# A change to a kernel

A Trainium2 kernel in Tile. Each change is traced through the code before it is run; then its result is given, and at the end why.

## The inputs

From the reference program:

~~~python
D_MODEL = 1024
BATCH = 1
SEQ = 1024
DEPTH = 1
DEC_BATCH = 8
DEC_SEQ = 1
PAST_LEN = 2048
PAGE_SIZE = 128
HEAD_DIM = 64
HEADS_PER_GROUP = 4
DIL_GROUPS = ((128, 1), (512, 4), (2048, 16))
N_ATTN_HEADS = HEADS_PER_GROUP * len(DIL_GROUPS)
QKV_W = N_ATTN_HEADS * HEAD_DIM
ATTN_OUT = HEADS_PER_GROUP * HEAD_DIM
Q_BLOCK = 128
NUM_BUCKETS = 32
MAX_DISTANCE = 2048
D_INNER = 2 * D_MODEL
SSD_HEAD_DIM = 64
SSD_HEADS = D_INNER // SSD_HEAD_DIM
SSD_GROUPS = 8
D_STATE = 128
D_CONV = 4
CONV_DIM = D_INNER + 2 * SSD_GROUPS * D_STATE
SSD_CHUNK = 128
D_FF = 4 * D_MODEL
EPS = 1e-6
N_IN = 3 * QKV_W + D_INNER + CONV_DIM + SSD_HEADS + 2 * D_MODEL
kernel_name = 'hybrid_dilated_attn_ssd_decoder_step'
~~~

The reference program's inputs, by name, type and shape:

~~~text
x_prompt: float32 [1, 1024, 1024]
x_sample: float32 [8, 1, 1024]
cache_kv_g0: float32 [1, 8, 128, 2, 4, 64]
cache_kv_g1: float32 [1, 8, 512, 2, 4, 64]
cache_kv_g2: float32 [1, 8, 2048, 2, 4, 64]
state_ssm: float32 [1, 8, 32, 64, 128]
state_conv: float32 [1, 8, 3, 4096]
c_prompt: float32 [1, 1024]
c_sample: float32 [8, 1024]
rel_bias: float32 [32, 12]
w_ada: float32 [1, 1024, 6144]
b_ada: float32 [1, 6144]
norm1_g: float32 [1, 1024]
norm2_g: float32 [1, 1024]
w_in: float32 [1, 1024, 10528]
conv_w: float32 [1, 4, 4096]
conv_b: float32 [1, 4096]
dt_bias: float32 [1, 32]
a_log: float32 [1, 32]
d_skip: float32 [1, 32]
ssd_norm_g: float32 [1, 2048]
w_o_attn: float32 [1, 256, 1024]
w_o_ssd: float32 [1, 2048, 1024]
w_out: float32 [1, 1024, 1024]
w_up: float32 [1, 1024, 4096]
w_down: float32 [1, 4096, 1024]
final_g: float32 [1024]
~~~

## The kernel

This version passes the check below. Parts that the changes do not touch are left out, as marked.

~~~python
import math
from contextlib import ExitStack
import concourse.bass as bass
import concourse.tile as tile
from concourse import mybir
F32 = mybir.dt.float32
F32R = mybir.dt.float32r
I32 = mybir.dt.int32
AF = mybir.ActivationFunctionType
OP = mybir.AluOpType
AX = mybir.AxisListType
PSUM = bass.MemoryType.PSUM
DRAM = bass.MemoryType.DRAM
D = 1024
S = 1024
NB = 8
NT = S + NB
CH = [(0, 384), (384, 384), (768, 264)]
GROUPS = [(128, 1), (512, 4), (2048, 16)]
EPS = 1e-6
# ... lines 21 to 23 left out
R_BADA, R_N1, R_N2, R_CB, R_SG = 0, 48, 56, 64, 96
def dap(src, offset, ap):
    return bass.AP(tensor=src.tensor, offset=src.offset + offset, ap=ap)
# ... lines 27 to 31 left out
def _trunk(ctx, tc, nc, I, O):
    V, A, P, T = nc.vector, nc.scalar, nc.gpsimd, nc.tensor
    dma = nc.sync.dma_start
    ctx.enter_context(tc.manual_schedule(engines={mybir.EngineType.PE}))
    consts = ctx.enter_context(tc.tile_pool(name="consts", bufs=1))
    dram = ctx.enter_context(tc.tile_pool(name="dram", bufs=1, space=DRAM))
    psum = ctx.enter_context(tc.tile_pool(name="psum", bufs=1, space=PSUM))
    wp = ctx.enter_context(tc.tile_pool(name="wp", bufs=1))
# ... lines 40 to 42 left out
    def ps_():
        return psum.tile([128, 512], F32, name="ps", tag="ps", bufs=5)
# ... lines 45 to 49 left out
    w_in, w_ada, w_oa, w_os, w_out, w_up, w_dn = (
        I[n].rearrange("o a b -> (o a) b") for n in
        ('w_in', 'w_ada', 'w_o_attn', 'w_o_ssd', 'w_out', 'w_up', 'w_down'))
    lastw = [None]
    raws = [(wp, 3)]
    def load_raw(src, r0, kt, c0, n, pool=None, bufs=None):
        if not pool:
            raws.append(raws.pop(0))
            pool, bufs = raws[-1]
        raw = pool.tile([128, 512], F32, name="wraw", tag="wraw", bufs=bufs)
        raw = raw[:, :kt * n].rearrange("p (a b) -> p a b", a=kt)
        cols = src.shape[1]
        lastw[0] = dma(raw, dap(src, r0 * cols + c0, [[cols, 128], [128 * cols, kt], [1, n]]))
        return raw
    def load_w(src, r0, kt, c0, n, side=False, into=None, raw=None):
        if raw is None:
            raw = load_raw(src, r0, kt, c0, n)
        if into:
            hi, lo = into
        elif side:
            hi = wp.tile([128, 256], F32R, name="shi", tag="shi", bufs=2)
            lo = wp.tile([128, 256], F32R, name="slo", tag="slo", bufs=2)
        else:
            hi = wp.tile([128, 512], F32R, name="whi", tag="whi", bufs=4)
            lo = wp.tile([128, 512], F32R, name="wlo", tag="wlo", bufs=4)
        hi, lo = (x[:, :kt * n].rearrange("p (a b) -> p a b", a=kt) for x in (hi, lo))
        A.copy(hi, raw)
        P.tensor_tensor(lo, raw, hi, op=OP.subtract)
        return hi, lo
    class Dense:
        def __init__(self, src, r0, c0, n, x, evac, pre=None, halo=0):
            self.a = (src, r0, c0, n, x, evac, pre)
            self.halo = halo
            self.units = self.raw = None
# ... lines 84 to 89 left out
        def load(self, into=None, kt=4):
            if self.units is None:
                self.fetch(kt)
                src, r0, c0, n, *_ = self.a
                self.units = [None] * self.nk
                for i, raw in enumerate(self.raw):
                    k = i * self.kt
                    u = min(self.kt, self.nk - k)
                    hi, lo = load_w(src, 0, u, c0, n, into=into[i] if into else None, raw=raw)
                    self.units[k:k + u] = [(hi[:, i, :], lo[:, i, :]) for i in range(u)]
        def steps(self):
            src, r0, c0, n, x, evac, pre = self.a
            if pre:
                pre()
            xh, xl = x if isinstance(x, tuple) else x()
            nk = len(xh)
            for ci, (t0, nt) in enumerate(CH):
                idle = 0
                while gated[0] and live[ci // 2] >= CKB[ci // 2] - 1 and idle < 20:
                    clock[0] += 1
                    idle = 0 if pump(2) else idle + 1
                ps = ps_mm()
                m = nt + (self.halo if ci else 0)
                for k in range(nk):
                    wh, wl = self.units[k]
                    a, b = xh[k][ci], xl[k][ci]
                    T.matmul(ps[:n, :m], wh, a, start=(k == 0), stop=False)
                    T.matmul(ps[:n, :m], wh, b, start=False, stop=False)
                    T.matmul(ps[:n, :m], wl, a, start=False, stop=(k == nk - 1))
                evac(ci, t0, nt, ps)
                yield
    sides = []
    live = [0, 0]
    gated = [0]
    clock = [0]
    def rest(n):
        t = clock[0] + n
        while clock[0] < t:
            yield 'wait'
    def pump(n):
        done = 0
        while n > 0:
            for g in list(sides):
                r = next(g, 'end')
                if r == 'end':
                    sides.remove(g)
                if r != 'wait':
                    break
            else:
                return done
            n -= 1
            done += 1
        return done
    def drain():
        while sides:
            clock[0] += 1
            pump(2)
    nxt = []
    def run(jobs, pace=0.0, after=None, ahead=1):
        credit = 0.0
        jobs = list(jobs)
        for i, job in enumerate(jobs):
            job.load()
            if i + 1 < len(jobs):
                jobs[i + 1].load()
            elif after is not None:
                after.load()
            for j in jobs[i + 2:i + 1 + ahead]:
                j.fetch()
            for _ in job.steps():
                clock[0] += 1
                credit += pace
                k = int(credit)
                credit -= k
                pump(k)
    cst = consts.tile([128, 257], F32, name="cst")
    dma(cst, I['c_masks'])
    ident, tri, ones = cst[:, :128], cst[:, 128:256], cst[:, 256:]
    vecT = consts.tile([128, 112], F32, name="vecT")
# ... lines 169 to 176 stand in the diff
    dcy = consts.tile([128, 8, 32], F32, name="dcy")
# ... lines 178 to 183 stand in the diff
    ac_d = dram.tile([2, 32, 1024], F32, name="ac_d")
    HALO = 4
    hx_ = h_tiles(HALO)
    hh, hl = hx_
    h_ = tuple([[t[:, HALO if ci else 0:] for ci, t in enumerate(r)] for r in x] for x in hx_)
    def rsqrt_cols(y, v, t):
        V.tensor_scalar(y.bitcast(I32), v.bitcast(I32), -0.5, 1597463007.0, op0=OP.mult, op1=OP.add)
        for _ in range(3):
            V.tensor_tensor(t, v, y, op=OP.mult)
# ... lines 193 to 241 stand in the diff
            T.matmul(ps[:, i:i + 1], sq[:, i * 128:(i + 1) * 128], ones, start=True, stop=True)
        r = pool.tile([128, 3, 3], F32, name="rstd", tag="rstd", bufs=2)
# ... lines 244 to 342 stand in the diff
        return ckp.tile([128, (384, 264)[k]], dt, name="ck", tag=f"ck{k}", bufs=CKB[k])
    def abig():
        return at.tile([128, NT], F32, name="big", tag="big", bufs=12)
    def bias_side():
        relb = dp.tile([33, 12], F32, name="relb")
        V.memset(relb, -1e30)
        dma(relb[:32], I['rel_bias'])
        ohs = []
        for g in range(3):
            ohs.append(dp.tile([33, 384], F32, name="oh", tag="oh", bufs=2))
            dma(ohs[g], I['c_onehot'][:, g, :])
        yield from rest(2)
        for g in range(3):
            oh = ohs[g]
            for h in range(4 * g, 4 * g + 4):
                ps = ps_()
                T.matmul(ps[:, :384], relb[:, h:h + 1].to_broadcast([33, 128]), oh, start=True, stop=True)
                st = dp.tile([128, 384], F32, name="rep", tag="oh2", bufs=2)
                V.tensor_copy(st, ps[:, :384])
                dma(rep_d[h], st)
                if h % 2:
                    yield from rest(1)
    def attn_jobs(u, tiles):
        g, t = divmod(u, 2)
        dil = GROUPS[g][1]
        jobs = []
        for w, c in enumerate((Q_C, K_C, V_C)):
            def pre():
                tiles.append(qk[u % 2].tile([128, NT], F32, name="big", tag="big", bufs=3))
            def evac(ci, t0, nt, ps, w=w):
                dst = tiles[w]
                n = min(S, t0 + nt) - t0
                i0 = t0 // dil
                o = dst[:, :S].rearrange("p (r i) -> p i r", r=dil)[:, i0:i0 + n // dil, :]
                i = ps[:, :n].rearrange("p (i r) -> p i r", r=dil)
                if w == 0:
                    A.mul(o, i, 0.125)
                elif w == 1:
                    A.copy(o, i)
                else:
                    V.tensor_copy(o, i)
                if nt > n:
                    if w == 0:
                        V.tensor_scalar(dst[:, S:], ps[:, n:nt], 0.125, None, op0=OP.mult)
                    else:
                        V.tensor_copy(dst[:, S:], ps[:, n:nt])
                    if w == 2:
                        tiles.append('made')
            jobs.append(Dense(w_in, 0, c + g * 256 + t * 128, 128, h_, evac, pre=pre))
        return jobs
    def attn_side(u, tiles):
        while len(tiles) < 4:
            yield 'wait'
        g, t = divmod(u, 2)
        win, dil = GROUPS[g]
        off = min(win, 2048)
        qt, kt, vt = tiles[:3]
        ko = O[f'kv_g{g}_prompt']
        bias = at.tile([128, 2, 256], F32, name="bias", tag="bias", bufs=2)
        h0 = 4 * g + 2 * t
        if g < 2:
            dma(bias, dap(rep_d, h0 * 128 * 384 + 127, [[383, 128], [128 * 384, 2], [1, 256]]))
        else:
            V.memset(bias, -1e30)
            for r in range(2):
                dma(bias[r * 64:(r + 1) * 64, :, r * 64:(r + 1) * 64],
                    dap(rep_d, h0 * 128 * 384 + 255, [[383, 64], [128 * 384, 2], [1, 64]]))
# ... lines 410 to 414 left out
        def tok(j):
            kout = j == 7 if g == 0 else (j % 2 == 1 if g == 1 else True)
            kv = vtok[j] = at.tile([128, 2, 128], F32, name="kv", tag="kv", bufs=5)
            ps = ps_()
            T.transpose(ps[:, 128:256], vt[:, j * 128:(j + 1) * 128], ident)
            if not kout:
                A.copy(kv[:, 1, :], ps[:, 128:256])
# ... lines 422 to 432 left out
        def scores(j):
            nk = 128 * len(kbs[j])
            b0 = 128 if (g < 2 and nk == 128) else 0
            st = sts[j] = at.tile([128, 2, 256], F32, name="st", tag="st", bufs=4)
# ... lines 437 to 448 left out
            for hb in range(2):
                A.activation(st[:, hb, :nk], st[:, hb, :nk], AF.Exp, bias=nm[:, hb:hb + 1],
                             accum_out=lm[:, hb:hb + 1])
        def turn(j):
            ps = ps_()
            n = len(kbs[j])
            for kb in range(n):
                for hb in range(2):
                    i = 2 * kb + hb
                    T.transpose(ps[:, i * 128:(i + 1) * 128], sts[j][:, hb, kb * 128:(kb + 1) * 128], ident)
            pt = pts[j] = at.tile([128, 4, 128], F32, name="pt", tag="pt", bufs=2)
            (A.copy if j % 2 else V.tensor_copy)(pt.rearrange("p a b -> p (a b)")[:, :256 * n], ps[:, :256 * n])
        def values(j):
            ps = ps_()
# ... lines 463 to 470 left out
            base = u * NT * 132
            if g == 0:
                dma(dap(att_d, base + j * 128 * 132, [[132, 128], [1, 132]]), o)
            elif g == 1:
                dma(dap(att_d, base + ((j // 2) + (j % 2) * 512) * 132, [[4 * 132, 128], [1, 132]]), o)
            else:
                for r in range(2):
                    dma(dap(att_d, base + (2 * j + r) * 132, [[16 * 132, 64], [1, 132]]),
                        o[r * 64:(r + 1) * 64])
        yield from rest(1)
        for j in range(11):
            if j < 8:
                scores(j)
                tok(j)
            if j == 0:
                row = at.tile([8, 3, 128], F32, name="row", tag="row", bufs=1)
                ps = ps_()
                for w in range(3):
                    T.transpose(ps[:8, w * 128:(w + 1) * 128], tiles[w][:, S:], ident)
                V.tensor_copy(row.rearrange("p k c -> p (k c)"), ps[:8, :384])
                dma(dap(qkv_d, g * 8 * 768 + t * 128, [[768, 8], [256, 3], [1, 128]]), row)
                dma(dap(O[f'kv_g{g}_sample'], (off - 1) * 512 + t * 128, [[off * 512, 8], [256, 2], [1, 128]]),
                    row[:, 1:3, :])
                rowed.add(u)
            if 2 <= j < 10:
                turn(j - 2)
            if j >= 3:
                values(j - 3)
            yield from rest(1)
    rowed = set()
    def decode_attn(g):
        while 2 * g + 1 not in rowed:
            yield 'wait'
        yield from rest(1)
        win, dil = GROUPS[g]
        off = min(win, 2048)
        cache = I[f'cache_kv_g{g}']
        row = dc.tile([8, 3, 256], F32, name="row", tag="row", bufs=1)
        dma(row.rearrange("p k c -> p (k c)"), qkv_d[g])
        bd = dc.tile([8, 4, 129], F32, name="bd", tag="bd", bufs=1)
        dma(bd, dap(rep_d, g * 4 * 128 * 384 + 127, [[384, 8], [128 * 384, 4], [1, 129]]))
        sc = dc.tile([128, 4, 8], F32, name="sc", tag="sc", bufs=1)
        for b in range(8):
            qb = dc.tile([128, 256], F32, name="qb", tag="qb", bufs=2)
            dma(qb, dap(qkv_d, (g * 8 + b) * 768, [[0, 128], [1, 256]]))
            kc = dc.tile([128, 256], F32, name="kc", tag="kc", bufs=4)
            dma(kc, dap(cache, b * off * 512, [[dil * 512, 128], [1, 256]]))
            P.tensor_tensor(kc, kc, qb, op=OP.mult)
            V.tensor_reduce(sc[:, :, b], kc.rearrange("p (h d) -> p h d", h=4), axis=AX.X, op=OP.add)
            if b % 2:
                yield from rest(1)
        yield from rest(2)
# ... lines 523 to 527 left out
        ps = ps_()
# ... lines 529 to 535 left out
        V.tensor_reduce(mx, sm, axis=AX.X, op=OP.max)
        V.tensor_copy(so_[:, :, 130:132], mx.rearrange("p (t h) -> p t h", t=2))
        V.tensor_scalar(sn[:, 4:8], mx, -1.0, None, op0=OP.mult)
        for h in range(4):
            A.activation(sm[:, h, :], sm[:, h, :], AF.Exp, bias=sn[:, 4 + h:5 + h],
                         accum_out=so_[:, h // 2, 128 + h % 2:129 + h % 2])
        yield from rest(3)
        ps = ps_()
# ... lines 544 to 570 left out
        ps = ps_()
# ... lines 572 to 579 left out
    def dt_side(dp):
        raw = dtraw
# ... lines 582 to 589 left out
        ps = ps_()
# ... lines 591 to 595 left out
        pv = ps[:, :288].rearrange("p (c h) -> p c h", h=32)
# ... lines 597 to 604 left out
        V.tensor_scalar(t, u, 2.0, None, op0=OP.add)
        V.reciprocal(t, t)
        V.tensor_tensor(t, t, u, op=OP.mult)
        V.tensor_tensor(t2, t, t, op=OP.mult)
# ... lines 609 to 611 left out
        V.scalar_tensor_tensor(p, p, 1.0, t, op0=OP.add, op1=OP.mult)
        V.tensor_scalar(x, x, 0.0, None, op0=OP.max)
        V.scalar_tensor_tensor(dtk, p, 2.0, x, op0=OP.mult, op1=OP.add)
# ... lines 615 to 640 left out
        ps = ps_()
# ... lines 642 to 648 left out
        ps = ps_()
# ... lines 650 to 659 left out
    def z_jobs(gi, tl):
        jobs = []
        for t in range(2):
            tl['z'].append([None] * 3)
            def evac(ci, t0, nt, ps, t=t):
                dst = tl['z'][t][ci] = ck(nt, 1)
                th = sa.tile([128, 384], F32, name="th", tag="th", bufs=2)
# ... lines 667 to 671 left out
    def x_jobs(gi, tl):
        chans = [gi * 256, gi * 256 + 128, 2048 + gi * 128, 3072 + gi * 128]
        st = {}
        def fin():
            pt = ps_()
# ... lines 677 to 686 left out
        for i, ch in enumerate(chans):
            f = ch // 128
            tl['x'].append([None] * 3)
            def evac(ci, t0, nt, ps, i=i, f=f):
                n = min(S, t0 + nt) - t0
                w = [cwT[:, k, f:f + 1] for k in range(4)]
                bias = vecT[:, R_CB + f:R_CB + f + 1]
# ... lines 694 to 701 left out
                if nt > n:
                    V.scalar_tensor_tensor(acc[:, n:nt], ps[:, x0 + n:x0 + nt], w[3], cvs[:, f, :],
                                           op0=OP.mult, op1=OP.add)
                    if i == 0:
                        st['last'] = sa.tile([128, 4, 11], F32, name="last", tag="last", bufs=2)
                    A.copy(st['last'][:, i, :], ps[:, x0 + n - 3:x0 + nt])
                th = sa.tile([128, 384], F32, name="th", tag="th", bufs=2)
# ... lines 709 to 715 left out
    def ssd_sides(gi, tl):
# ... lines 717 to 721 left out
        def decode():
            while tl['nx'] < 12:
                yield 'wait'
# ... lines 725 to 727 left out
            rb = sa.tile([11, 256], F32, name="rb", tag="tail", bufs=2)[:8].rearrange("p (k n) -> p k n", k=2)
# ... lines 729 to 734 left out
            def load(bh):
                if bh > 3:
                    return
                bc = sd.tile([128, 2, 2, 128], F32, name="bc", tag="bc", bufs=2)
                dma(bc, dap(bc_d, gi * 2048 + bh * 256, [[0, 128], [1024, 2], [128, 2], [1, 128]]))
                hs_ = []
                for t in range(2):
                    r0 = bh * 2 * 262144 + (4 * gi + 2 * t) * 8192
                    hst = sd.tile([128, 2, 128], F32, name="hst", tag="hst", bufs=3)
                    dma(hst, dap(ws, r0, [[128, 128], [262144, 2], [1, 128]]))
                    hs_.append((r0, hst))
                got[bh] = bc, hs_
# ... lines 747 to 767 left out
        A_, S_ = {}, {}
        D_ = {}
        def load(c):
            if c > 7:
                return
            ar = D_[c] = sd.tile([128, 4, 128], F32, name="ar", tag="ar", bufs=3)
            dma(ar, dap(ac_d, 4 * gi * 1024 + c * 128, [[0, 128], [1024, 4], [1, 128]]))
        def prep(c):
# ... lines 776 to 782 left out
            pt = ps_()
# ... lines 784 to 797 left out
            for h in range(4):
                A.activation(ar[:, h, :], ar[:, h, :], AF.Relu, bias=acs[:, c, 4 * gi + h:4 * gi + h + 1],
                             scale=-1.0)
# ... lines 801 to 803 left out
        def state(c):
# ... lines 805 to 807 left out
            st = S_[c] = sd.tile([128, 256], F32, name="state", tag="state", bufs=3)
# ... lines 809 to 859 left out
        def project():
# ... lines 861 to 866 left out
            for f in range(8):
                fetch(f + 1)
                hi, lo = w[f]
# ... lines 870 to 883 left out
        def chunks():
            while gi and tls[gi - 1]['c'] < 8:
                yield 'wait'
            for c in range(3):
                load(c)
            while tl['nx'] < 12:
                yield 'wait'
# ... lines 891 to 911 left out
            A.copy(fin, ps[:, :256].rearrange("p (t n) -> p t n", t=2))
            dma(dap(O['ssm_prompt'], 4 * gi * 8192, [[128, 128], [16384, 2], [1, 128]]), fin)
            yield
        def finish_():
            for ci in range(3):
                while tl['c'] < min(8, 3 * ci + 3) or tl['nz'] < 6 or (ci == 2 and not tl['dec']):
                    yield 'wait'
                yield from rest(1)
                sums(ci)
                yield from rest(2)
                rstd(ci)
                yield from rest(2)
# ... lines 924 to 926 left out
        return [finish_(), chunks(), decode()]
    def finish(gens):
        idle = 0
        while any(g in sides for g in gens):
            clock[0] += 1
            idle = 0 if pump(2) else idle + 1
            assert idle < 50
# ... lines 934 to 953 stand in the diff
    finish(ats[:5])
    qk_cm[0].__exit__(None, None, None)
    ck_cm = tc.tile_pool(name="ck", bufs=1)
    ckp = ck_cm.__enter__()
    sa_cm = tc.tile_pool(name="sa", bufs=1)
    sa = sa_cm.__enter__()
    cvs = sa.tile([128, 32, 8], F32, name="cvs")
    def conv_side():
        scv = I['state_conv'].rearrange("l b k c -> (l b k) c")
        cs = []
        for f in range(0, 32, 3):
            n = min(3, 32 - f)
            cs.append(ck())
            dma(cs[-1][:24, :n * 128], scv[:, f * 128:(f + n) * 128])
        yield
        yield from rest(1)
        for f0 in (0, 16):
            ps = ps_()
            for i in range(16):
                f = f0 + i
                T.transpose(ps[:, i * 24:(i + 1) * 24], cs[f // 3][:24, (f % 3) * 128:(f % 3) * 128 + 128],
                            ident[:24, :24])
            pv = ps[:, :384].rearrange("p (i b k) -> p i k b", i=16, k=3)
            fs = slice(f0, f0 + 16)
            c, t = (sa.tile([128, 384], F32, name="th", tag="th", bufs=2)[:, :128]
                    .rearrange("p (i b) -> p i b", i=16) for _ in range(2))
# ... lines 980 to 990 left out
    run(x_jobs(0, tls[0]), after=zj0[0], pace=4)
# ... lines 992 to 1007 left out
    run(main, pace=4.0)
    tas = {}
    def ga_job(f):
        def ev(ci, t0, nt, ps):
            t = tas[f, ci] = ck(nt, 1)
            A.activation(t[:, :nt], ps[:, :nt], AF.Tanh, scale=0.5)
        return Dense(w_in, 0, GA_C + f * 128, 128, h_, ev)
    def gs_job(f):
        def ev(ci, t0, nt, ps):
            t = ck(nt)
            A.activation(t[:, :nt], ps[:, :nt], AF.Tanh, scale=0.5)
            s = sacc[f][:, t0:t0 + nt]
            V.scalar_tensor_tensor(s, t[:, :nt], 1.0, s, op0=OP.add, op1=OP.mult)
        return Dense(w_in, 0, GS_C + f * 128, 128, h_, ev)
    gs = [gs_job(f) for f in range(8)]
    run([ga_job(f) for f in range(8)], pace=4, after=gs[0])
    gated[0] = 0
    drain()
    sd_cm.__exit__(None, None, None)
    sa_cm.__exit__(None, None, None)
    mg_cm = tc.tile_pool(name="mg", bufs=1)
    mg = mg_cm.__enter__()
    A2 = A1
    V.tensor_scalar(A2, mod[:, 32:40, :], 1.0, None, op0=OP.add)
    V.tensor_tensor(A2, A2, vecT[:, R_N2:R_N2 + 8, None].to_broadcast([128, 8, 9]), op=OP.mult)
    V.tensor_scalar(mod[:, 16:24, :], mod[:, 16:24, :], 0.5, None, op0=OP.mult)
    ath = [mg.tile([128, NT], F32R, name=f"ath{t}") for t in range(2)]
    atlo = [mg.tile([128, NT], F32R, name=f"atl{t}") for t in range(2)]
# ... lines 1036 to 1046 stand in the diff
            V.tensor_tensor(mx[:n], m[:n, 0, :, 130:132], m[:n, 1, :, 130:132], op=OP.max)
            V.tensor_tensor(mx[:n], mx[:n], m[:n, 2, :, 130:132], op=OP.max)
            V.tensor_tensor(e[:n], m[:n, :, :, 130:132], mx[:n, None].to_broadcast([n, 3, 2, 2]), op=OP.subtract)
            A.activation(e[:n], e[:n], AF.Exp)
            V.tensor_tensor(w[:n], e[:n], m[:n, :, :, 128:130], op=OP.mult)
            V.tensor_tensor(mx[:n], w[:n, 0], w[:n, 1], op=OP.add)
            V.tensor_tensor(mx[:n], mx[:n], w[:n, 2], op=OP.add)
            V.reciprocal(mx[:n], mx[:n])
            V.tensor_tensor(e[:n], e[:n], mx[:n, None].to_broadcast([n, 3, 2, 2]), op=OP.mult)
            for g in range(3):
                uv = m[:n, g, :, :128].rearrange("p t (h d) -> p t h d", h=2)
                P.tensor_tensor(uv, uv, e[:n, g, :, :, None].to_broadcast([n, 2, 2, 64]), op=OP.mult)
            V.tensor_tensor(m[:n, 0, :, :128], m[:n, 0, :, :128], m[:n, 1, :, :128], op=OP.add)
            V.tensor_tensor(m[:n, 0, :, :128], m[:n, 0, :, :128], m[:n, 2, :, :128], op=OP.add)
        def turn(j):
            n = 128 if j < 8 else 8
            m = ms[j]
            ps = ps_()
            for t in range(2):
                T.transpose(ps[:, t * 128:t * 128 + n], m[:n, 0, t, :128], ident[:n, :n])
            for t in range(2):
# ... lines 1068 to 1078 stand in the diff
            s = sacc[f][:, t0:t0 + nt]
            V.scalar_tensor_tensor(t, t, 1.0, ps[:, :nt], op0=OP.add, op1=OP.mult)
            P.tensor_tensor(s, s, t, op=OP.add)
            A.copy(g_[0][f][ci], s)
            V.tensor_tensor(g_[1][f][ci], s, g_[0][f][ci], op=OP.subtract)
            if ci == 2:
                oa_done.append(f)
        return Dense(w_oa, 0, f * 128, 128, at2, ev)
    def add_gated(x, t0, nt, ps, gate):
        n = min(S, t0 + nt) - t0
        V.scalar_tensor_tensor(x[:, t0:t0 + n], ps[:, :n], gate[:, 0:1], x[:, t0:t0 + n],
                               op0=OP.mult, op1=OP.add)
        if nt > n:
            tm = consts.tile([128, 8], F32, name="gtmp", tag="gtmp", bufs=2)
            V.tensor_tensor(tm, ps[:, n:nt], gate[:, 1:9], op=OP.mult)
            V.tensor_tensor(x[:, S:], x[:, S:], tm, op=OP.add)
    def wo_job(f):
        def ev(ci, t0, nt, ps):
            add_gated(x1[f], t0, nt, ps, mod[:, 16 + f, :])
            sl = slice(t0, t0 + nt)
            if f == 0:
                A.activation(ssq[ci][:, :nt], x1[f][:, sl], AF.Square)
            else:
                sq = ck(nt)
                A.activation(sq[:, :nt], x1[f][:, sl], AF.Square)
                V.tensor_tensor(ssq[ci][:, :nt], ssq[ci][:, :nt], sq[:, :nt], op=OP.add)
# ... lines 1105 to 1141 stand in the diff
    run(gs, pace=3.0)
    finish([mgs])
    g_ = h_tiles()
    x1 = acc_tiles()
    oa_done = []
    wo = [wo_job(f) for f in range(8)]
# ... lines 1148 to 1154 stand in the diff
    wo_n = [0, 0, 0]
    def norm2(ci):
        t0, nt = CH[ci]
        sl = slice(t0, t0 + nt)
        n = min(S, t0 + nt) - t0
        while wo_n[ci] < 8:
            yield 'wait'
        if nt < 384:
            V.memset(ssq[ci][:, nt:], 0.0)
        yield from rest(1)
        r = rstd_cols(ssq[ci], 1.0 / D, EPS, n2)
        yield from rest(1)
        ps = ps_()
        for i in range(3):
            T.transpose(ps[:, i * 128:(i + 1) * 128], r[:, i:i + 1].to_broadcast([128, 128]), ident)
        for f in range(8):
            t = n2.tile([128, 384], F32, name="ht", tag="ht", bufs=3)
            V.tensor_tensor(t[:, :nt], x1[f][:, sl], ps[:, :nt], op=OP.mult)
            A.activation(t[:, :n], t[:, :n], AF.Identity, bias=mod[:, 24 + f, 0:1], scale=A2[:, f, 0:1])
            if nt > n:
                V.tensor_tensor(t[:, n:nt], t[:, n:nt], A2[:, f, 1:9], op=OP.mult)
                V.tensor_tensor(t[:, n:nt], t[:, n:nt], mod[:, 24 + f, 1:9], op=OP.add)
# ... lines 1177 to 1179 left out
    def run_by_chunk(jobs, pace, after=()):
        gens = [j.steps() for j in jobs]
        after = list(after)
        for ci in range(3):
# ... lines 1184 to 1189 left out
    def up_job(f, x, i):
        def ev(ci, t0, nt, ps):
            dh, dl = x[0][i], x[1][i]
            sl = slice(t0, t0 + nt)
# ... lines 1194 to 1212 left out
    while norms[0] in sides:
# ... lines 1214 to 1253 left out
    with tc.tile_pool(name="fn", bufs=1) as fn:
# ... lines 1255 to 1262 left out
        def turn(j, f0, f1, ps=None, c0=0):
            n, sl = out_rows(j)
            if j not in rows:
                rows[j] = fn.tile([128, 1024], F32, name="xo", tag="xo", bufs=3)
            if ps is None:
                ps = ps_()
            for k in range(f0, f1):
                T.transpose(ps[:n, c0 + (k - f0) * 128:c0 + (k - f0 + 1) * 128], x1[k][:, sl], ident)
            def evac(acc):
                w = (f1 - f0) * 128
                A.activation(jk[:n, :w], ps[:n, c0:c0 + w], AF.Square, accum_out=acc[:n])
                V.tensor_tensor(rows[j][:n, f0 * 128:f1 * 128], ps[:n, c0:c0 + w],
                                fgb[:n, f0 * 128:f1 * 128], op=OP.mult)
            return evac
        def put(j, r):
            n, sl = out_rows(j)
# ... lines 1279 to 1284 left out
        def final(ci):
            s2 = fn.tile([128, 6, 3], F32, name="s2", tag="s2", bufs=2)
            V.memset(s2[:, :3], 1.0)
            js = range(3 * ci, 3 * ci + 3)
            for f0, f1 in ((0, 4), (4, 8)) if ci < 2 else ((0, 4), (4, 6), (6, 8)):
                while dn[ci] < f1:
                    yield 'wait'
# ... lines 1292 to 1311 left out
        run(ups[7], after=downs[0])
# ... lines 1313 to 1318 left out
        gens = [d.steps() for d in downs]
        for ci in range(3):
# ... lines 1321 to 1335 left out
    for g, (_, dil) in enumerate(GROUPS):
# ... lines 1337 to 1367 left out
def kernel(**inputs):
# ... lines 1369 to 1374 left out
    I = {n: nc.dram_tensor(n, a.shape, mybir.dt.from_np(a.dtype), kind="ExternalInput").ap()
# ... lines 1376 to 1381 left out
~~~

## The check

Each version is built for the chip and then run in the instruction-level simulator with its race detector on. The run must end, and the outputs must be finite and agree with the reference within bounds. A version can fail by a data race, a semaphore race, a deadlock, NaN or inf, wrong values, a read of memory that it has not written, or a refusal by the build. The simulator fills memory that was never written with NaN and refuses most reads of bytes that still belong to an earlier tile. Tile gives a tile its slot at its first write; tiles of one tag take their slots in the order in which the code first writes them, while other ready work may be reordered; a deadlock over slots is found when the kernel is built.

## Change 1, to the kernel above

~~~diff
--- before.py
+++ after.py
@@ -169,8 +169,6 @@
     cwT = consts.tile([128, 4, 32], F32, name="cwT")
     mod = consts.tile([128, 48, 9], F32, name="mod")
     cT = consts.tile([128, 8, 9], F32, name="cT")
-    chl = consts.tile([128, 8, 18], F32R, name="chl")
-    chz = consts.tile([128, 8, 18], F32R, name="chz")
     A1 = consts.tile([128, 8, 9], F32, name="A1")
     dtk = consts.tile([128, 9, 32], F32, name="dtk")
     acs = consts.tile([128, 8, 32], F32, name="acs")
@@ -178,6 +176,7 @@
     cdk = consts.tile([128, 8, 32], F32, name="cdk")
     dsel = consts.tile([128, 16, 17], F32, name="dsel")
     att_d = dram.tile([3, 2, NT, 132], F32, name="att_d")
+    xT_d = dram.tile([8, 128, NT], F32, name="xT_d")
     rep_d = dram.tile([12, 128, 384], F32, name="rep_d")
     qkv_d = dram.tile([3, 8, 768], F32, name="qkv_d")
     bc_d = dram.tile([8, 2, 8, 128], F32, name="bc_d")
@@ -193,49 +192,41 @@
             V.scalar_tensor_tensor(t, t, -0.5, y, op0=OP.mult, op1=OP.mult)
             V.scalar_tensor_tensor(y, t, 1.5, y, op0=OP.add, op1=OP.mult)
     class Mod:
-        def __init__(self, c, pool, bufs):
-            self.c = c
-            self.pool, self.bufs = pool, bufs
-            self.r, self.w = {}, {}
+        def __init__(self, q, pool, bufs):
+            self.q, self.pool, self.bufs = q, pool, bufs
+            self.r = {}
         def raw(self, k):
             if k < 8:
-                self.r[k] = load_raw(w_ada, 128 * k, 1, 512 * self.c, 512, self.pool, self.bufs[0])
-        def split(self, k):
-            if k < 8:
-                raw = self.r[k][:, 0, :]
-                hi, lo = self.w[k] = [self.pool.tile([128, 512], F32R, name=n, tag=n, bufs=self.bufs[1])
-                                      for n in ("mhi", "mlo")]
-                A.copy(hi, raw)
-                (V if k % 2 else P).tensor_tensor(lo, raw, hi, op=OP.subtract)
+                r = self.r[k] = self.pool.tile([128, 2048], F32, name="wada", tag="wada", bufs=self.bufs)
+                lastw[0] = dma(r, dap(w_ada, 128 * k * 6 * D + 2048 * self.q, [[6 * D, 128], [1, 2048]]))
         def steps(self, slow=False):
-            ahead = self.bufs[1] - 1
-            for k in range(self.bufs[0]):
+            m = self.pool.tile([128, 512], F32, name="m4", tag="m4", bufs=1)
+            P.memset(m, 0.0)
+            for k in range(self.bufs):
                 self.raw(k)
-            for k in range(ahead):
-                self.split(k)
             if slow:
-                yield from rest(1)
+                yield from rest(2)
             ps = ps_() if slow else ps_mm()
             for k in range(8):
-                self.split(k + ahead)
-                self.raw(k + self.bufs[0])
-                hi, lo = self.w[k]
-                T.matmul(ps[:18, :], chl[:, k, :], hi, start=(k == 0), stop=False)
-                T.matmul(ps[:18, :], chz[:, k, :], lo, start=False, stop=(k == 7))
-                if slow:
-                    yield from rest(1)
-            m = self.pool.tile([18, 512], F32, name="m18", tag="m18", bufs=1)
-            V.tensor_copy(m, ps[:18, :])
+                for j in range(4):
+                    T.matmul(ps[32 * j:32 * j + 9, :], cT[:, k, :], self.r[k][:, 512 * j:512 * (j + 1)],
+                             start=(k == 0), stop=(k == 7))
+                self.raw(k + self.bufs)
+                yield from rest(2 if slow else 0)
+            for j in range(4):
+                sl = slice(32 * j, 32 * j + 9)
+                (A.copy if j % 2 else V.tensor_copy)(m[sl], ps[sl])
             if slow:
                 yield from rest(1)
             pt = ps_()
             for i in range(4):
-                T.transpose(pt[:, i * 18:(i + 1) * 18], m[:, i * 128:(i + 1) * 128], ident[:18, :18])
-            pv = pt[:, :72].rearrange("p (f c) -> p f c", c=18)
-            f0 = 4 * self.c
-            V.tensor_tensor(mod[:, f0:f0 + 4, :], pv[:, :, :9],
-                            vecT[:, R_BADA + f0:R_BADA + f0 + 4, None].to_broadcast([128, 4, 9]), op=OP.add)
-            V.tensor_tensor(mod[:, f0:f0 + 4, :], pv[:, :, 9:], mod[:, f0:f0 + 4, :], op=OP.add)
+                T.transpose(pt[:, i * 128:(i + 1) * 128], m[:, i * 128:(i + 1) * 128], ident)
+            f0 = 16 * self.q
+            V.tensor_tensor(mod[:, f0:f0 + 16, :].rearrange("p (j i) c -> p j i c", i=4),
+                            pt.rearrange("p (i j c) -> p j i c", i=4, j=4)[:, :, :, :9],
+                            vecT[:, R_BADA + f0:R_BADA + f0 + 16].rearrange("p (j i) -> p j i", i=4)[:, :, :, None]
+                            .to_broadcast([128, 4, 4, 9]), op=OP.add)
+            yield
     def rstd_cols(sq, scale, eps, pool):
         ps = ps_()
         for i in range(3):
@@ -244,99 +235,107 @@
         V.tensor_scalar(r[:, 1], ps[:, :3], scale, eps, op0=OP.mult, op1=OP.add)
         rsqrt_cols(r[:, 0], r[:, 1], r[:, 2])
         return r[:, 0]
+    qk_cm = [tc.tile_pool(name="qka", bufs=1), tc.tile_pool(name="qkb", bufs=1, side="right")]
+    qk = [qk_cm[0].__enter__(), None]
     dr_cm = tc.tile_pool(name="dr", bufs=1)
     dr = dr_cm.__enter__()
     dtraw = dr.tile([32, NT], F32, name="dtraw")
     def dt_evac(ci, t0, nt, ps):
         V.tensor_copy(dtraw[:, t0:t0 + nt], ps[:32, :nt])
     dj = Dense(w_in, 0, DT_C, 32, h_, dt_evac)
-    with tc.tile_pool(name="p0", bufs=1) as p0:
-        c9 = p0.tile([9, 1024], F32, name="c9")
-        dma(c9[0:1], I['c_prompt'])
-        dma(c9[1:9], I['c_sample'])
-        v1 = p0.tile([112, 128], F32, name="v1")
-        dma(v1[0:48], I['b_ada'].rearrange("o (a b) -> (o a) b", b=128))
-        dma(v1[48:56], I['norm1_g'].rearrange("o (a b) -> (o a) b", b=128))
-        dma(v1[56:64], I['norm2_g'].rearrange("o (a b) -> (o a) b", b=128))
-        dma(v1[64:96], I['conv_b'].rearrange("o (a b) -> (o a) b", b=128))
-        dma(v1[96:112], I['ssd_norm_g'].rearrange("o (a b) -> (o a) b", b=128))
-        v2 = p0.tile([128, 128], F32, name="v2")
-        dma(v2, I['conv_w'].rearrange("o k (a b) -> (o k a) b", b=128))
-        ss = p0.tile([128, 9], F32, name="ss")
-        V.memset(ss, 1.0)
-        xt = []
-        def load_x(j):
-            x = p0.tile([128, 1024], F32, name="xt", tag="xt", bufs=9)
+    p0_cm = tc.tile_pool(name="p0", bufs=1)
+    p0 = p0_cm.__enter__()
+    px_cm = tc.tile_pool(name="px", bufs=1)
+    px = px_cm.__enter__()
+    def xt_tile():
+        return px.tile([128, 1024], F32, name="xt", tag="xt", bufs=5)
+    c9 = xt_tile()[:9]
+    dma(c9[0:1], I['c_prompt'])
+    dma(c9[1:9], I['c_sample'])
+    xt = []
+    def load_x(ci):
+        for j in range(3 * ci, 3 * ci + 3):
+            x = xt_tile()
             if j < 8:
                 dma(x, I['x_prompt'][0, j * 128:(j + 1) * 128, :])
             else:
                 dma(x[:8], I['x_sample'].rearrange("b o d -> (b o) d"))
             xt.append(x)
-        th = p0.tile([9, 1024], F32, name="th")
-        A.activation(th, c9, AF.Tanh, scale=0.5)
-        V.scalar_tensor_tensor(c9, th, 1.0, c9, op0=OP.add, op1=OP.mult)
-        ps = ps_()
+    mod0 = Mod(0, p0, 3).steps()
+    v1 = px.tile([112, 128], F32, name="v1")
+    dma(v1[0:48], I['b_ada'].rearrange("o (a b) -> (o a) b", b=128))
+    dma(v1[48:56], I['norm1_g'].rearrange("o (a b) -> (o a) b", b=128))
+    dma(v1[56:64], I['norm2_g'].rearrange("o (a b) -> (o a) b", b=128))
+    dma(v1[64:96], I['conv_b'].rearrange("o (a b) -> (o a) b", b=128))
+    dma(v1[96:112], I['ssd_norm_g'].rearrange("o (a b) -> (o a) b", b=128))
+    v2 = px.tile([128, 128], F32, name="v2")
+    dma(v2, I['conv_w'].rearrange("o k (a b) -> (o k a) b", b=128))
+    ss = p0.tile([128, 9], F32, name="ss")
+    V.memset(ss, 1.0)
+    rs = p0.tile([128, 2, 9], F32, name="rs")
+    load_x(0)
+    th = xt_tile()[:9]
+    A.activation(th, c9, AF.Tanh, scale=0.5)
+    V.scalar_tensor_tensor(c9, th, 1.0, c9, op0=OP.add, op1=OP.mult)
+    ps = ps_()
+    for k in range(8):
+        T.transpose(ps[:, k * 9:k * 9 + 9], c9[:, k * 128:(k + 1) * 128], ident[:9, :9])
+    A.mul(cT, ps[:, :72].rearrange("p (k c) -> p k c", c=9), 0.5)
+    ps = ps_()
+    T.transpose(ps[:, :112], v1, ident[:112, :112])
+    T.transpose(ps[:, 128:256], v2, ident)
+    V.tensor_copy(vecT, ps[:, :112])
+    A.mul(cwT, ps[:, 128:256].rearrange("p (k f) -> p k f", k=4), 0.5)
+    A.mul(vecT[:, R_CB:R_CB + 32], vecT[:, R_CB:R_CB + 32], 0.5)
+    xn = {}
+    def make_x(ci):
+        js = range(3 * ci, 3 * ci + 3)
+        t0, nt = CH[ci]
+        for j in js:
+            n = 128 if j < 8 else 8
+            junk = px.tile([128, 1024], mybir.dt.bfloat16, name="junk", tag="junk", bufs=1)
+            A.activation(junk[:n], xt[j][:n], AF.Square, accum_out=ss[:n, j:j + 1])
+        c3 = slice(3 * ci, 3 * ci + 3)
+        V.tensor_scalar(ss[:, c3], ss[:, c3], 1.0 / D, EPS, op0=OP.mult, op1=OP.add)
+        rsqrt_cols(rs[:, 0, c3], ss[:, c3], rs[:, 1, c3])
+        st = {}
         for k in range(8):
-            T.transpose(ps[:, k * 9:k * 9 + 9], c9[:, k * 128:(k + 1) * 128], ident[:9, :9])
-        A.mul(cT, ps[:, :72].rearrange("p (k c) -> p k c", c=9), 0.5)
-        zero = p0.tile([128, 144], F32, name="zero")
-        V.memset(zero, 0.0)
-        V.tensor_copy(chz.rearrange("p k c -> p (k c)"), zero[:, :144])
-        V.tensor_copy(chl[:, :, :9], cT)
-        V.tensor_copy(chz[:, :, :9], cT)
-        V.tensor_tensor(chl[:, :, 9:], cT, chl[:, :, :9], op=OP.subtract)
-        ps = ps_()
-        T.transpose(ps[:, :112], v1, ident[:112, :112])
-        T.transpose(ps[:, 128:256], v2, ident)
-        V.tensor_copy(vecT, ps[:, :112])
-        A.mul(cwT, ps[:, 128:256].rearrange("p (k f) -> p k f", k=4), 0.5)
-        A.mul(vecT[:, R_CB:R_CB + 32], vecT[:, R_CB:R_CB + 32], 0.5)
-        mods = [Mod(c, p0, (9, 4)) for c in (2, 3, 0, 1)]
-        for i, m in enumerate(mods):
-            for _ in m.steps():
-                pass
-        for j in range(9):
-            load_x(j)
-        V.tensor_scalar(A1, mod[:, 8:16, :], 1.0, None, op0=OP.add)
-        V.tensor_tensor(A1, A1, vecT[:, R_N1:R_N1 + 8, None].to_broadcast([128, 8, 9]), op=OP.mult)
-        rs = p0.tile([128, 2, 9], F32, name="rs")
-        junk = p0.tile([128, 1024], F32, name="junk")
-        def make_h(ci):
-            js = range(3 * ci, 3 * ci + 3)
-            for j in js:
+            if k % 2 == 0:
+                st[k] = st[k + 1] = px.tile([128, 2, 384], F32, name="xT", tag="xT", bufs=3)
+            ps = ps_()
+            for i, j in enumerate(js):
                 n = 128 if j < 8 else 8
-                A.activation(junk[:n], xt[j][:n], AF.Square, accum_out=ss[:n, j:j + 1])
-            c3 = slice(3 * ci, 3 * ci + 3)
-            V.tensor_scalar(ss[:, c3], ss[:, c3], 1.0 / D, EPS, op0=OP.mult, op1=OP.add)
-            rsqrt_cols(rs[:, 0, c3], ss[:, c3], rs[:, 1, c3])
-            for j in js:
-                n = 128 if j < 8 else 8
-                V.tensor_scalar(xt[j][:n], xt[j][:n], rs[:n, 0, j:j + 1], None, op0=OP.mult)
-            t0, nt = CH[ci]
-            np_ = min(S, t0 + nt) - t0
-            for k in range(8):
-                ps = ps_()
+                T.transpose(ps[:, i * 128:i * 128 + n], xt[j][:n, k * 128:(k + 1) * 128], ident[:n, :n])
+            A.copy(st[k][:, k % 2, :nt], ps[:, :nt])
+            if k == 0:
+                rb = ps_()
                 for i, j in enumerate(js):
-                    n = 128 if j < 8 else 8
-                    T.transpose(ps[:, i * 128:i * 128 + n], xt[j][:n, k * 128:(k + 1) * 128], ident[:n, :n])
-                h = p0.tile([128, 384], F32, name="h", tag="h", bufs=4)
-                A.activation(h[:, :np_], ps[:, :np_], AF.Identity, bias=mod[:, k, 0:1], scale=A1[:, k, 0:1])
-                if nt > np_:
-                    V.tensor_tensor(h[:, np_:nt], ps[:, np_:nt], A1[:, k, 1:9], op=OP.mult)
-                    V.tensor_tensor(h[:, np_:nt], h[:, np_:nt], mod[:, k, 1:9], op=OP.add)
-                V.tensor_copy(h_[0][k][ci], h[:, :nt])
-                (P if k % 2 else V).tensor_tensor(h_[1][k][ci], h[:, :nt], h_[0][k][ci], op=OP.subtract)
-                if ci:
-                    for x, y in zip(hx_, h_):
-                        A.copy(x[k][ci][:, :HALO], y[k][ci - 1][:, CH[ci - 1][1] - HALO:])
-        dj.load()
-        dsteps = dj.steps()
-        for ci in range(3):
-            make_h(ci)
-            next(dsteps)
+                    T.transpose(rb[:, i * 128:(i + 1) * 128], rs[:, 0, j:j + 1].to_broadcast([128, 128]), ident)
+            x = xn[k, ci] = p0.tile([128, nt], F32, name="xn", tag=f"xn{ci}", bufs=8)
+            V.tensor_tensor(x, st[k][:, k % 2, :nt], rb[:, :nt], op=OP.mult)
+            if k % 2:
+                dma(xT_d[k - 1:k + 1, :, t0:t0 + nt].rearrange("k p t -> p k t"), st[k][:, :, :nt])
+    def make_h(ci):
+        t0, nt = CH[ci]
+        n = min(S, t0 + nt) - t0
+        for k in range(8):
+            x = xn[k, ci]
+            V.tensor_scalar(x[:, :n], x[:, :n], A1[:, k, 0:1], mod[:, k, 0:1], op0=OP.mult, op1=OP.add)
+            if nt > n:
+                V.tensor_tensor(x[:, n:nt], x[:, n:nt], A1[:, k, 1:9], op=OP.mult)
+                V.tensor_tensor(x[:, n:nt], x[:, n:nt], mod[:, k, 1:9], op=OP.add)
+            A.copy(h_[0][k][ci], x)
+            V.tensor_tensor(h_[1][k][ci], x, h_[0][k][ci], op=OP.subtract)
+            if ci:
+                for y, z in zip(hx_, h_):
+                    A.copy(y[k][ci][:, :HALO], z[k][ci - 1][:, CH[ci - 1][1] - HALO:])
+    make_x(0)
+    for _ in mod0:
+        pass
+    V.tensor_scalar(A1, mod[:, 8:16, :], 1.0, None, op0=OP.add)
+    V.tensor_tensor(A1, A1, vecT[:, R_N1:R_N1 + 8, None].to_broadcast([128, 8, 9]), op=OP.mult)
+    make_h(0)
     ckp = None
-    at_cm = tc.tile_pool(name="at", bufs=1, side="right")
-    at = at_cm.__enter__()
     def ck(n=384, count=0, dt=F32):
         k = int(n <= 264)
         live[k] += count
@@ -934,20 +933,41 @@
     tls = [dict(z=[], x=[], nz=0, nx=0, c=0, dec=0) for _ in range(8)]
     atl = [[] for _ in range(6)]
     aj = [attn_jobs(u, atl[u]) for u in range(6)]
+    first = [dj] + aj[0]
+    wt = [p0.tile([128, 2048], F32R, name="wada", tag="wada", bufs=3) for _ in range(2)]
+    dj.load(into=[(wt[0][:, i * 256:i * 256 + 128], wt[0][:, i * 256 + 128:i * 256 + 256]) for i in range(2)])
+    aj[0][0].load()
+    load_x(1)
+    aj[0][1].load()
+    aj[0][2].load(into=[(wt[1][:, i * 1024:i * 1024 + 512], wt[1][:, i * 1024 + 512:i * 1024 + 1024])
+                        for i in range(2)])
+    load_x(2)
+    gens = [j.steps() for j in first]
+    make_x(1)
+    for ci in range(3):
+        for i, g in enumerate(gens):
+            next(g)
+            clock[0] += 1
+            if i == 0 and ci < 2:
+                make_h(ci + 1)
+            if i == 1 and ci == 0:
+                make_x(2)
+                px_cm.__exit__(None, None, None)
+    p0_cm.__exit__(None, None, None)
+    at_cm = tc.tile_pool(name="at", bufs=1, side="right")
+    at = at_cm.__enter__()
     dc_cm = tc.tile_pool(name="dc", bufs=1, side="right")
     dc = dc_cm.__enter__()
-    qk_cm = [tc.tile_pool(name="qka", bufs=1, side="right"), tc.tile_pool(name="qkb", bufs=1, side="right")]
-    qk = [None, qk_cm[1].__enter__()]
-    qk[0] = qk_cm[0].__enter__()
+    qk[1] = qk_cm[1].__enter__()
     dp_cm = tc.tile_pool(name="dt", bufs=1)
     dp = dp_cm.__enter__()
     dts = dt_side(dp)
-    mods = (x for c in (4, 5, 8, 9, 6) for x in Mod(c, dp, (2, 2)).steps(True))
+    mods = (x for q in (1, 2) for x in Mod(q, dp, 2).steps(True))
     sides.extend([dts, bias_side(), mods])
     ats = [attn_side(u, atl[u]) for u in range(6)]
     sides.extend(ats)
     sides.append(x for g in range(3) for x in decode_attn(g))
-    run([x for u in range(6) for x in aj[u]], pace=4.0)
+    run([x for u in range(1, 6) for x in aj[u]], pace=4.0)
     finish([dts, mods])
     dp_cm.__exit__(None, None, None)
     dr_cm.__exit__(None, None, None)
@@ -1036,11 +1056,14 @@
     at2 = tuple([chs(t) for t in x] for x in (ath, atlo))
     def merge():
         ms = {}
+        def load(j):
+            n = 128 if j < 8 else 8
+            m = ms[j] = mg.tile([128, 3, 2, 132], F32, name="m", tag="m", bufs=3)
+            dma(m[:n].rearrange("p g t c -> p (g t) c"),
+                dap(att_d, j * 128 * 132, [[132, n], [NT * 132, 6], [1, 132]]))
         def weigh(j):
             n = 128 if j < 8 else 8
-            m = ms[j] = mg.tile([128, 3, 2, 132], F32, name="m", tag="m", bufs=1)
-            dma(m[:n].rearrange("p g t c -> p (g t) c"),
-                dap(att_d, j * 128 * 132, [[132, n], [NT * 132, 6], [1, 132]]))
+            m = ms[j]
             mx = mg.tile([128, 2, 2], F32, name="mx", tag="mx", bufs=2)
             e = mg.tile([128, 3, 2, 2], F32, name="e", tag="e", bufs=2)
             w = mg.tile([128, 3, 2, 2], F32, name="w", tag="w", bufs=2)
@@ -1068,11 +1091,14 @@
                 sl = slice(j * 128, j * 128 + n)
                 A.copy(ath[t][:, sl], ps[:, t * 128:t * 128 + n])
                 V.tensor_tensor(atlo[t][:, sl], ps[:, t * 128:t * 128 + n], ath[t][:, sl], op=OP.subtract)
-        for j in range(9):
-            weigh(j)
-            yield from rest(2)
-            turn(j)
-        yield
+        for j in range(12):
+            if j < 9:
+                load(j)
+            if 1 <= j < 10:
+                weigh(j - 1)
+            if j >= 3:
+                turn(j - 3)
+            yield from rest(1)
     def oa_job(f):
         def ev(ci, t0, nt, ps):
             t = tas[f, ci][:, :nt]
@@ -1105,37 +1131,12 @@
             wo_n[ci] += 1
         return Dense(w_out, 0, f * 128, 128, lambda: g_, ev)
     def xT_side():
-        for part in range(3):
-            js = [8] if part == 2 else range(4 * part, 4 * part + 4)
-            xr = {}
-            for q, (c0, n) in enumerate(((0, 384), (384, 384), (768, 256))):
-                for j in js:
-                    t = xr[j, q] = ck(n)
-                    if j < 8:
-                        dma(t[:, :n], I['x_prompt'][0, j * 128:(j + 1) * 128, c0:c0 + n])
-                    else:
-                        dma(t[:8, :n], I['x_sample'].rearrange("b o d -> (b o) d")[:, c0:c0 + n])
+        for f in range(8):
+            while len(oa_done) <= f:
+                yield 'wait'
+            yield from rest(1)
+            dma(x1[f], xT_d[f])
             yield
-            for f in range(8):
-                while len(oa_done) <= f:
-                    yield 'wait'
-                cols = slice((f % 3) * 128, (f % 3) * 128 + 128)
-                if part < 2 or f == 0:
-                    ps = ps_()
-                if part < 2:
-                    for i, j in enumerate(js):
-                        T.transpose(ps[:, i * 128:(i + 1) * 128], xr[j, f // 3][:, cols], ident)
-                    A.copy(x1[f][:, part * 512:(part + 1) * 512], ps)
-                else:
-                    T.transpose(ps[:, f * 8:f * 8 + 8], xr[8, f // 3][:8, cols], ident[:8, :8])
-                    if f == 7:
-                        for i in range(8):
-                            A.copy(x1[i][:, S:], ps[:, i * 8:i * 8 + 8])
-                if f % 2:
-                    yield
-    md_cm = tc.tile_pool(name="md", bufs=1)
-    md = md_cm.__enter__()
-    sides.append(x for c in (7, 10, 11) for x in Mod(c, md, (2, 2)).steps(True))
     sides.append(merge())
     oa = [oa_job(f) for f in range(8)]
     mgs = list(sides)[-1]
@@ -1148,7 +1149,6 @@
     sides.append(xT_side())
     run(oa, pace=0.7, after=wo[0])
     drain()
-    md_cm.__exit__(None, None, None)
     n2_cm = tc.tile_pool(name="n2", bufs=1, side="right")
     n2 = n2_cm.__enter__()
     ssq = [n2.tile([128, 384], F32, name=f"ssq{i}") for i in range(3)]
~~~

### Trace

1. The diff, hunk by hunk.
 - Constants: `chl` and `chz` go; a DRAM tile `xT_d` [8,128,1032] arrives.
 - `Mod`: takes a third `q` of 2048 columns, loads F32 `wada` tiles, runs four matmuls into partitions 0, 32, 64 and 96 of one bank, stages through `m4`, transposes, and writes 16 rows of `mod`.
 - Prologue: pools `qka` (now left), `p0` and `px`; `xt` has 5 slots; `make_x` makes raw and normalised transposes, and `make_h` applies the modulation.
 - First jobs: `dj` and `aj[0]` run chunk by chunk, with `wt` tiles from tag `wada`; `at` opens later.
 - Sides: `mods` uses q = 1 and 2.
 - `merge`: becomes three staggered stages with 3 `m` slots.
 - `xT_side`: one DMA per f from `xT_d`; the `md` pool goes.

2. `Mod` accumulation. Question: do four open groups in one bank clear each other's bits? Lines: `T.matmul(ps[32 * j:32 * j + 9, :], cT[:, k, :], ...` with `start=(k == 0)`. At k=0 the starts cover partitions 0-31, 32-63, 64-95 and 96-127. The Trainium skill's PSUM page gives the cleared region as the bank times the 32-partition quadrants written, so j=1's start leaves j=0's bits alone. At k=1..7 each adds in its own quadrant; k=7 stops. Output starts of 0/32/64/96 are the legal column tiles, N=512 is one bank, and both operands are F32 in SBUF. No group is disturbed.

3. `Mod` staging. Only rows 32j..32j+8 of `ps` are read. `P.memset(m, 0.0)` writes all 128 rows of `m`, in SBUF, which Pool may touch; the four copies overwrite nine rows each. The full transpose of `m` thus reads only written bytes. Column i*128+32j+c of `pt` is row f0+4j+i, condition c. The rearrangement `"p (i j c) -> p j i c"` sends it to `mod` row `(j i)`: weight column 512j+128i is row 4j+i, which agrees. Each of q = 0, 1, 2 covers 16 rows, 48 in all. The add has one PSUM input and one SBUF input.

4. `wada` slots. For q=0 with 3 slots, k=0..2 load first. After k=0's matmuls are emitted, `self.raw(3)` takes slot 0's successor, and so on to k=7 where `raw(10)` does nothing. With two slots in `dt` the same holds. The later `wt` pair uses slots freed by those matmuls. `rest(0)` yields nothing, and the final bare `yield` is consumed by `for _ in mod0`.

5. `xt` slots. Order of first writes: c9, x0, x1, x2, th, filling five. `load_x(1)` needs three: c9 and th are free after the transposes, x0 after `make_x(0)`, which is emitted earlier. `load_x(2)` needs three: x1 and x2 free two; x8 waits for one of x3..x5, read in `make_x(1)`, emitted after the load. Can that be a cycle? `make_x(1)` needs its `xT` staging slots, whose stores are other DMAs. x8's DMA has no slot and so is not ready, while those stores are and may go ahead. Nothing in `make_x(1)` needs x8, so the wait is finite.

6. `make_x` contents. For j=8 only 8 rows are loaded; Square reads `xt[j][:n]`, and `ss` was memset to 1.0, so `rs` is finite everywhere. `rb[p,q]` = rs[q], used to column nt = 264 of 384. `rb` stays live through k=0..7 while each `ps` of that loop is freed by its copy: at most two or so of five slots are needed, and slots come from a free pool. `junk` is bf16, but `accum_out` goes to the F32 `ss`, so the sum is not narrowed.
 The store uses `st[k][:, :, :nt]` after both halves were written at k-1 and k; the last chunk has 264 columns including 1024..1031. It holds x before the multiplication by `rb`, which the residual needs.

7. `make_h`. x is `xn[k, ci]`, [128,nt]; scalars `A1[:, k, 0:1]` and `mod[:, k, 0:1]` exist because `mod0` and the two A1 lines precede `make_h(0)`. At ci=2, n=256 and the remaining 8 columns use conditions 1..8. The halo copy reads chunk ci-1, made earlier.

8. Interleaved jobs. ci=0: `make_x(1)` done; dj step 0; `make_h(1)`; q step 0; `make_x(2)`; `px` closes; k and v steps. ci=1: dj step 1 reads h chunk 1, then `make_h(2)` follows. ci=2: dj step 2 reads chunk 2, made one trip earlier. No step reads h before it is emitted. `pre()` runs at each first `next`, so `tiles` is q, k, v, then 'made'.
 Weights: the first two `aj[0]` jobs take 2+2 of four `whi` slots; `dj` uses columns 0..511 of `wt[0]` and the v job 0..2047 of `wt[1]`. No fifth slot is asked for.

9. Space at the prologue's peak, from printed lines. consts about 9,696; wp 6,144+8,192+8,192+2,048+2,048 = 26,624; h, taken as 16×1040×4 = 66,560; qka 12,384; dr 4,128; p0 24,576+33,024+2,048+160 = 59,808; px 20,480+1,024+2,048+9,216 = 32,768. Sum 211,968. The limit is about 212,800, so about 800 remain. Lines 40-49 and the helper that makes h are left out, so the sum is not closed exactly. In the next phase the `dt` pool's Mod grows from 14,336 to 18,432 and consts shrink by 1,152, a net 2,944 against an unseen total.

10. Pool order. Left: qka, dr, p0, px; exits are px, p0, then dt, dr, then qka after `finish(ats[:5])`. Right: at, dc, qkb. The left stack unwinds in reverse, and `ats[:5]` includes u=0,2,4, the users of `qk[0]`.

11. `merge`. j=0: load 0. j=3: load 3, weigh 2, turn 0. Load 3 needs m0's slot, freed by turn 0, which is emitted just after and depends only on weigh 0. No loop. j=11 turns 8, so all nine rows are done. With `md` gone, `list(sides)[-1]` is still `merge()`.

12. `xT_side`. `while len(oa_done) <= f` holds the write of `x1[f]` until the old accumulator's last reads are emitted; the eight stores to `xT_d` were emitted in the prologue, and Tile tracks the DRAM tile. `drain()` comes before the `wo` jobs. `mod` rows 24-31 and 40-47 now come from q = 1 and 2, completed by `finish([dts, mods])`.

13. Weighing. The riskiest new access is the four-quadrant accumulation, closed by `ps[32 * j:32 * j + 9, :]` on distinct quadrants; next is x8's slot, closed by step 5. The remaining doubt is space, with about 800 bytes left by the printed lines and some unseen. No certain fault stands, so the forecast is a pass, with a build refusal for space as the alternative.

Verdict before the run: it passes the check (chance of passing: 77 in 100).

### Result

The version produced NaN or inf.

~~~text
NonfiniteError: rep_d_85 has 65536 nan elements, 100%
~~~

## Trying a fix

The message counts 65536 NaN elements, 100% of a read of `rep_d`: 128*2*256, the `bias` load of `attn_side` for g < 2. Only `bias_side` writes `rep_d`, after `yield from rest(2)`. Before the change the three `aj[0]` jobs ran with the sides pumped, so rows 0 and 1 were emitted before 'made'. Moving `aj[0]` ahead of `sides.extend` leaves `tiles` at length 4 at the first pump. There `bias_side` rests, and `attn_side(0)` emits its load before any write, so Tile has no write to order it after. A repair must hold each load until heads 2u and 2u+1 are emitted. Gating `attn_side` also covers `decode_attn` through `rowed`. Dropping the rest keeps `attn_side(0)` ahead of the u = 2 tiles that reuse its three `qka` slots.

~~~diff
--- before.py
+++ after.py
@@ -343,4 +343,5 @@
     def abig():
         return at.tile([128, NT], F32, name="big", tag="big", bufs=12)
+    biased = []
     def bias_side():
         relb = dp.tile([33, 12], F32, name="relb")
@@ -351,5 +352,4 @@
             ohs.append(dp.tile([33, 384], F32, name="oh", tag="oh", bufs=2))
             dma(ohs[g], I['c_onehot'][:, g, :])
-        yield from rest(2)
         for g in range(3):
             oh = ohs[g]
@@ -360,4 +360,5 @@
                 V.tensor_copy(st, ps[:, :384])
                 dma(rep_d[h], st)
+                biased.append(h)
                 if h % 2:
                     yield from rest(1)
@@ -391,5 +392,5 @@
         return jobs
     def attn_side(u, tiles):
-        while len(tiles) < 4:
+        while len(tiles) < 4 or len(biased) < 2 * u + 2:
             yield 'wait'
         g, t = divmod(u, 2)
~~~

At the first pump that reaches it, `bias_side` emits heads 0 and 1, and the same round can pass the gate of `attn_side(0)`. Its j = 7 then likely falls at clock 9 of the run, before the u = 2 q write at clock 10. Later gates are met well ahead. No space is added. The remaining risks are yields in the left-out part of `dt_side` that delay this start, the tight space total, and a second fault not yet reached. Chance of passing: 82 in 100.

The patched version passed the check.

The pass confirms that `rep_d` is now written before `attn_side` reads it; the patched version was not run on a chip. `biased` with its gate cures the fault. Deleting `yield from rest(2)` gives up the pause between the input loads of `bias_side` and its first matmul, and no run tested that hunk alone or showed that the slots need it. The try's "At the first pump" leans on left-out lines of `dt_side`.

## Why change 1 failed

The deciding rule is from the code: a wait orders nothing but the progress it tests and what must be emitted before that progress. `while len(tiles) < 4` tests the jobs of `aj[0]`, not the bias rows. Until the change, those jobs' pumped steps gave `bias_side` time, so the count of `clock` during the build, and no test of the rows, put the write ahead of the read in program order. A read emitted before its write is ordered as a read followed by a write, and no dependency can supply the data. A chip would read stale DRAM as bias and be harmed (not run).

The trace in hindsight. No step traced the start of the sides. Step 8 came nearest: "`tiles` is q, k, v, then 'made'". It stopped there, without asking who waits on that length or what else the delay had guaranteed.

Scanning `[dts, bias_side, mods]` followed by `ats` would have shown the two printed `rest(2)` waits, then an `attn_side(0)` whose condition already holds. Step 12 asked who writes `xT_d` before its read; the same question about `rep_d` was never put, because its lines are unchanged. Step 13 therefore ranked the wrong risks.

Step 12 also miscounts: `make_x` stores at odd k, four times for each of three chunks, so twelve stores to `xT_d`, not eight. Its conclusion on order still holds. The terms of the space sum in step 9 other than h recount correctly from the printed lines.

To carry over. When work is moved ahead of cooperative generators, recheck each generator whose only gate is that work's progress. Step the scheduler's first scan and confirm that every buffer such a generator reads has its write already emitted.
